# A change to a kernel

A Trainium2 kernel in Tile. Each change is traced through the code before it is run; then its result is given, and at the end why.

## The inputs

From the reference program:

~~~python
D_MODEL = 1024
BATCH = 1
SEQ = 1024
DEPTH = 2
GRID_W = 64
CTX_LEN = 256
HD = 64
D_A = D_MODEL // 2
D_B = D_MODEL - D_A
H_A = D_A // (2 * HD)
H_B = D_B // HD
QBLK = 128
WIN_R = 8
WIN_C = 16
ROPE_THETA = 10000.0
D_RNN = D_MODEL
N_RG_BLOCKS = 8
RG_BW = D_RNN // N_RG_BLOCKS
RG_C = 8.0
CONV_RNN = 4
D_FF = ((8 * D_MODEL // 3 + 127) // 128) * 128
CONV_FFN = 3
N_EVEN = (DEPTH + 1) // 2
N_ODD = DEPTH // 2
DEEPNORM_ALPHA = (2 * DEPTH) ** 0.25
DEEPNORM_BETA = (8 * DEPTH) ** -0.25
NORM_EPS = 1e-5
kernel_name = 'hybrid_diffattn_natten_rglru_dit'
_drawn_inputs = setup_inputs
def setup_inputs(seed: int = 0) -> dict:
    key = jax.random.key(seed)
    keys = list(jax.random.split(key, 40))
    f32 = jnp.float32
    def nrm(shape, scale):
        return jax.random.normal(keys.pop(), shape, f32) * scale
    u = jax.random.uniform(keys.pop(), (N_ODD, 2, D_RNN), f32, 0.81, 0.998)
    s = u ** (1.0 / RG_C)
    beta = DEEPNORM_BETA
    return {
        'x': nrm((BATCH, SEQ, D_MODEL), 1.0),
        'c': nrm((BATCH, D_MODEL), 1.0),
        'ctx': nrm((BATCH, CTX_LEN, D_MODEL), 1.0),
        'c_ctx': nrm((D_MODEL,), 1.0),
        'ada_w': nrm((DEPTH, D_MODEL, 6 * D_MODEL), 0.5 * D_MODEL ** -0.5),
        'ada_b': nrm((DEPTH, 6 * D_MODEL), 0.01),
        'ln1_g': 1.0 + nrm((DEPTH, D_MODEL), 0.02),
        'ln1_b': nrm((DEPTH, D_MODEL), 0.02),
        'ln2_g': 1.0 + nrm((DEPTH, D_MODEL), 0.02),
        'ln2_b': nrm((DEPTH, D_MODEL), 0.02),
        'ffn_w_up': nrm((DEPTH, D_MODEL, 2 * D_FF), D_MODEL ** -0.5),
        'ffn_conv_w': nrm((DEPTH, CONV_FFN, 2 * D_FF), CONV_FFN ** -0.5),
        'ffn_conv_b': nrm((DEPTH, 2 * D_FF), 0.01),
        'ffn_w_down': nrm((DEPTH, D_FF, D_MODEL), beta * D_FF ** -0.5),
        'att_w_in': nrm((N_EVEN, D_MODEL, 3 * (D_A + D_B)), D_MODEL ** -0.5),
        'att_w_out': nrm((N_EVEN, D_A + D_B, D_MODEL), beta * (D_A + D_B) ** -0.5),
        'diff_lq1': nrm((N_EVEN, HD), 0.1),
        'diff_lk1': nrm((N_EVEN, HD), 0.1),
        'diff_lq2': nrm((N_EVEN, HD), 0.1),
        'diff_lk2': nrm((N_EVEN, HD), 0.1),
        'diff_subln_g': 1.0 + nrm((N_EVEN, 2 * HD), 0.02),
        'na_rpb': nrm((N_EVEN, H_B, 2 * WIN_R - 1, 2 * WIN_C - 1), 0.02),
        'rnn_w_in': nrm((N_ODD, D_MODEL, 2 * D_RNN), D_MODEL ** -0.5),
        'rnn_conv_w': nrm((N_ODD, CONV_RNN, D_RNN), CONV_RNN ** -0.5),
        'rnn_conv_b': nrm((N_ODD, D_RNN), 0.01),
        'rg_a_param': jnp.log(s) - jnp.log1p(-s),
        'rg_wa': nrm((N_ODD, 2, N_RG_BLOCKS, RG_BW, RG_BW), RG_BW ** -0.5),
        'rg_ba': nrm((N_ODD, 2, N_RG_BLOCKS, RG_BW), 0.01),
        'rg_wx': nrm((N_ODD, 2, N_RG_BLOCKS, RG_BW, RG_BW), RG_BW ** -0.5),
        'rg_bx': nrm((N_ODD, 2, N_RG_BLOCKS, RG_BW), 0.01),
        'rnn_w_out': nrm((N_ODD, D_RNN, D_MODEL), beta * D_RNN ** -0.5),
    }
def setup_inputs(seed=0):
    import zlib
    import numpy as np
    out = dict(_drawn_inputs(seed))
    spreads = {}
    factors = {'ctx': 3.754,
     'ada_b': 5.01,
     'ffn_conv_b': 34.593,
     'diff_lq1': 8.0,
     'diff_lk1': 8.0,
     'diff_lq2': 8.0,
     'diff_lk2': 8.0,
     'diff_subln_g': 52.436,
     'na_rpb': 64.0,
     'rnn_conv_b': 8.0,
     'rg_ba': 64.0,
     'rg_bx': 64.0}
    for name, (base, spread) in spreads.items():
        noise = np.random.default_rng([zlib.crc32(name.encode()), seed]).standard_normal(out[name].shape)
        drawn = base * np.exp(spread * noise) if base else spread * noise
        out[name] = jnp.asarray(drawn.astype(out[name].dtype))
    for name, factor in factors.items():
        out[name] = (out[name] * factor).astype(out[name].dtype)
    return out
~~~

## The kernel

This version passes the check below. Parts that the changes do not touch are left out, as marked.

~~~python
# ... lines 1 to 4 stand in the diff
import concourse.tile as tile
from concourse import mybir
F32 = mybir.dt.float32
F32R = mybir.dt.float32r
AF = mybir.ActivationFunctionType
ALU = mybir.AluOpType
AX = mybir.AxisListType
PSUM = bass.MemoryType.PSUM
DRAM = bass.MemoryType.DRAM
P = 128
D = 1024
KD = D // P
TL = 1024
TC = 256
T = TL + TC
NT = T // P
NTL = TL // P
GW = 64
DFF = 2816
KF = DFF // P
# ... lines 25 to 32 left out
FINISH = "PPPPMMDD"
# ... lines 34 to 37 left out
C_END = C_RG + 48
class Kernel:
    def __init__(self, nc, tc, es, a):
        self.nc, self.tc, self.a, self.es = nc, tc, a, es
# ... lines 42 to 45 left out
        self.const = self.pool(es, "const", 1)
        self.ring = self.pool(es, "ring", 3)
        self.aring = None
        d = es.enter_context(tc.tile_pool(name="dram", bufs=1, space=DRAM))
        self.qk_s = [d.tile([P, T], F32, name=f"qk_s{i}", tag=f"qk_s{i}") for i in range(16)]
        self.v_s = d.tile([NT, P, D], F32, name="v_s", tag="v_s")
        self.att_s = d.tile([KD, P, T], F32, name="att_s", tag="att_s")
        self.g_s = d.tile([KF, P, T], F32, name="g_s", tag="g_s")
        self.x_s = [d.tile([NT, P, D], F32, name=f"x_s{i}", tag=f"x_s{i}") for i in range(3)]
        self.gate_s = d.tile([2, 2, KD, 2, P], F32, name="gate_s", tag="gate_s")
        self.r_s = d.tile([KD, P, TL], F32, name="r_s", tag="r_s")
    def pool(self, es, name, bufs, space=bass.MemoryType.SB, **kw):
        return es.enter_context(self.tc.tile_pool(name=name, bufs=bufs, space=space,
                                                  reuse_waits="tile", **kw))
# ... lines 60 to 65 left out
    def in_turn(self, key, first, last=None):
# ... lines 67 to 72 left out
    def split(self, raw, h, l, sub=None):
        self.cast = self.nc.scalar.copy(h, raw)
        (sub or self.nc.vector).tensor_sub(l, raw, h.bitcast(F32))
    def load_split(self, pool, src, shape, tag, rbufs, bufs, sub=None, cast=None):
        raw = pool.tile(shape, F32, name=tag + "r", tag=tag + "r", bufs=rbufs)
# ... lines 78 to 97 left out
    def setup(self):
# ... lines 99 to 103 left out
        self.s4 = c.tile([P, KD, 4], F32R, name="s4")
# ... lines 105 to 109 left out
        self.cv = c.tile([P, C_END], F32, name="cv")
# ... lines 111 to 134 left out
    def fold(self, i, l_ln, ln, l_mod, sh, sc, n=2):
# ... lines 136 to 139 left out
        A, B = self.modA[i][:, :, :n], self.modB[i][:, :, :n]
# ... lines 141 to 143 left out
    def ada(self, pool, jobs, b):
        nc = self.nc
        nr = max(2 if l == 0 or part < 2 else 1 for l, part in jobs)
        rows = pool.tile([P, nr, D], F32, name="c_rows")
        self.ld(rows, self.a["c_rows"][:nr].unsqueeze(0).to_broadcast([P, nr, D]))
        nc.scalar.activation(rows, rows, AF.Silu)
        bias = pool.tile([P, 2, 6, KD], F32, name="ada_b")
        self.ld(bias, self.a["ada_b"])
        for l, part in jobs:
            n = 2 if l == 0 or part < 2 else 1
            assert n <= nr
            sums = pool.tile([P, KD, 2], F32, name="sums", tag="sums", bufs=2)
            for k in range(KD):
                w = self.ring.tile([P, D], F32, name="wr", tag="wr")
                self.ld(w, self.a["ada_w"][l, part, k])
                for s in range(n):
                    out = w if s == n - 1 else self.banks(b, w=D)
                    nc.vector.scalar_tensor_tensor(out, w, 1.0, rows[:, s], op0=ALU.mult, op1=ALU.mult,
                                                   accum_out=sums[:, k, s:s + 1])
                if k < KD - 1:
                    yield
            nc.vector.scalar_tensor_tensor(
                self.modc[l][:, part, :, :n], sums[:, :, :n], 1.0 if part in (1, 4) else 0.0,
                bias[:, l, part].unsqueeze(2).to_broadcast([P, KD, n]), op0=ALU.add, op1=ALU.add)
            if part in (2, 5):
                row = (pool.tile([KD, 2, P], F32, name="row", tag="row") if n == 2 else
                       self.ln.tile([P, 512], F32, name="m", tag="m", bufs=2)[:KD, :2 * P].rearrange(
                           "k (s c) -> k s c", s=2))
                ps = self.bank()[:KD, :n * P]
                for s in range(n):
                    nc.tensor.transpose(ps[:, s * P:(s + 1) * P], self.modc[l][:, part, :, s], self.ident)
                nc.scalar.copy(row[:, :n], ps.rearrange("k (s c) -> k s c", s=n))
                self.st(self.gate_s[l, part // 3, :, :n], row[:, :n])
            yield
    def rows_to_channels(self, pool, ps, bias, dsts):
        nc = self.nc
        rows = pool.tile([5, 512], F32, name="ada_rows", tag="ada_rows", bufs=2)
        self.ld(rows[4:5], bias)
        nc.scalar.copy(rows[0:4], ps[0:4])
        pc = self.bank()
        for j in range(4):
            i = nc.tensor.matmul(pc[:, 2 * j:2 * j + 2], rows[:, j * P:(j + 1) * P],
# ... lines 186 to 189 left out
        for i, (dst, part) in enumerate(dsts):
            dst, src = dst.rearrange("p a b -> p (a b)"), pc[:, i * n:(i + 1) * n]
            if part in (1, 4):
# ... lines 193 to 195 left out
    def alloc_h(self, es, **kw):
        pool = self.pool(es, "h", 1, **kw)
        self.hh = pool.tile([P, KD, T], F32R, name="hh")
        self.hl = pool.tile([P, KD, T], F32R, name="hl")
    def alloc_q(self, es, ctx):
        pool = self.pool(es, "hq", 1, side="right")
        two = lambda name, w=(KD // 2, 512): tuple(pool.tile([P, *w], F32R, name=name + i) for i in "hl")
        self.q = {n: two(n) for n in ("b11", "b21", "b22")}
        self.hc = two("hc", (KD, TC)) if ctx else None
        self.es12 = ExitStack()
        p12 = self.pool(self.es12, "m12", 1, side="right")
        self.m12 = [p12.tile([P, 512], F32, name=f"m12{k}", tag=f"m12{k}") for k in range(KD // 2)]
    def modulate_q(self, ys, t0, fold):
        nc = self.nc
        half, s = t0 // 4, int(t0 >= NTL)
        n, c0 = len(ys) * P, t0 % 4 * P
        A, B = self.modA[fold], self.modB[fold]
        for k in range(KD):
            pt = self.bank()
            for i, y in enumerate(ys):
                nc.tensor.transpose(pt[:, i * P:(i + 1) * P], y[:, k * P:(k + 1) * P], self.ident)
            raw = half == 1 and k < KD // 2
            m = (self.m12[k][:, c0:c0 + n] if raw else
                 self.ln.tile([P, 512], F32, name="m", tag="m", bufs=2)[:, :n])
            nc.scalar.activation(m, pt[:, :n], AF.Identity, scale=A[:, k, s:s + 1], bias=B[:, k, s:s + 1])
            if not raw:
                q = (self.hc if s else self.q["b22" if half else "b21" if k >= KD // 2 else "b11"])
                h, l = (i[:, k if s else k % (KD // 2), c0:c0 + n] for i in q)
# ... lines 224 to 262 stand in the diff
            self.mm3(out, (w[0][:, k], w[1][:, k]),
                     (self.hh[:, k, c0:c0 + cn], self.hl[:, k, c0:c0 + cn]), k == 0, k == KD - 1)
            next(more, None)
    def qkv(self, esa):
        nc, a = self.nc, self.a
        with ExitStack() as es:
            pool = self.pool(es, "qkv", 1)
            hh, hl, m = self.hh, self.hl, self.modc[0]
            self.spare((7,))
            with ExitStack() as es1:
                vp = self.pool(es1, "vproj", 1)
                wv = []
                def w_v(half, k):
                    raw = self.ring.tile([P, 512], F32, name="wvr", tag="wr")
                    h = vp.tile([P, 512], F32R, name="wvh", tag=f"wvh{k}")
                    lo = vp.tile([P, 512], F32R, name="wvl", tag=f"wvl{k}")
                    self.ld(raw, a["w_v"][half, k])
                    self.split(raw, h, lo, nc.gpsimd)
                    wv.append((h, lo))
                def v_part(half, t, ps, ks):
                    sl = slice(t * P, (t + 1) * P)
                    for k in ks:
                        self.mm3(ps, (hh[:, k, sl], hl[:, k, sl]), wv[8 * half + k], k == 0,
                                 k == KD - 1)
                    if k == KD - 1:
                        v = vp.tile([P, 512], F32, name="v", tag="v", bufs=2)
                        nc.scalar.copy(v, ps)
                        self.st(self.v_s[t, :, half * 512:half * 512 + 512], v)
                self.ld_key, self.pe_key = "start", "start_pe"
                for q in range(4):
                    rows = self.banks(7)
                    for c in range(4):
                        raw = self.sets[0].tile([P, 2, 512], F32, name="ada_raw",
                                                tag=("kh0", "kh1", "kl0", "kl1", "v")[(4 * q + c) % 5])
                        w = [self.ring.tile([P, 2, 512], F32R, name="w" + i, tag="wq", bufs=6)
                             for i in "hl"]
                        self.ld(raw, a["ada0"][q, :, 2 * c:2 * c + 2])
                        n = 2 if q == 0 and c in (0, 3) else 1
                        for i in range(n):
                            sl = slice(i * 2 // n, (i + 1) * 2 // n)
                            self.split(raw[:, sl], w[0][:, sl], w[1][:, sl],
                                       nc.gpsimd if q and c % 2 == 0 else nc.vector)
                        for k, j in itertools.product(range(2), range(2)):
                            self.in_turn("start_pe", nc.tensor.matmul(
                                rows[0:4], self.s4[:, 2 * c + k], w[j][:, k],
                                start=c + k + j == 0, stop=c * k * j == 3))
                    if q:
                        for t in range(3):
                            v_part(0, t, self.banks(t), (2 * q - 1,))
                    self.rows_to_channels(pool, rows, a["ada0_b"][q:q + 1],
# ... lines 313 to 316 left out
                    for k in (2 * q, 2 * q + 1):
# ... lines 318 to 320 left out
                        for t0, tn in CHUNKS if k % 2 == 0 else ((0, TL), (TL, TC)):
                            t1, s = t0 + tn, int(t0 >= TL)
# ... lines 323 to 343 left out
            with ExitStack() as es1:
                qp = self.pool(es1, "qkproj", 1)
                more = self.ada(qp, [(0, p) for p in (2, 3, 4, 5)] + [(1, 0), (1, 1)], 0)
# ... lines 347 to 383 left out
    def heads(self, n, out, sub=None):
# ... lines 385 to 387 left out
        parts = []
        v = pool.tile([P, NT, P], F32, name="v", tag="v")
        out.append((parts, v))
        for m in range(2):
            rows = slice(m * 64, m * 64 + 64)
# ... lines 393 to 430 left out
    def attention(self):
        with ExitStack() as es:
# ... lines 433 to 435 left out
            units = [(d, h, b) for h in range(4) for b in range(NTL + 1)]
# ... lines 437 to 439 left out
            steps = [self.first] + [o.unit(*u) for o, *u in units[1:]]
# ... lines 441 to 448 left out
            def f(i, n=1):
                if due and due[0][0] <= i:
                    for _ in range(n):
                        if next(due[0][1], 0) == 0:
                            due.pop(0)
                            break
            for i in range(nd):
                last = i == nd - 1
# ... lines 457 to 501 left out
    def gates(self, pool, l, which, n):
        out = []
        for s in range(n):
            g = pool.tile([P, D], F32, name=f"g{s}")
            src = self.gate_s[l, which, :, s].unsqueeze(0)
            self.ld(g.rearrange("p (k c) -> p k c", k=KD), src.to_broadcast([P, KD, P]))
            out.append(g)
        return out
    def ln_vecs(self, pool, l, which):
        out = []
        for i in range(2):
            t_ = pool.tile([P, D], F32, name=f"lnv{i}")
            self.bcast_row(t_, self.a["lnv"][l * 4 + which * 2 + i:l * 4 + which * 2 + i + 1])
            out.append(t_)
        return out
    def ln_tile(self, pool, y, x, last):
        nc = self.nc
        s4 = pool.tile([P, 4], F32, name="s4", tag="s4", bufs=4)
        sm, nm, sq, rs = (s4[:, i:i + 1] for i in range(4))
# ... lines 521 to 525 left out
        if not last:
# ... lines 527 to 529 left out
    def modulate(self, ys, t0, fold):
        nc = self.nc
        s = 0 if t0 < NTL else 1
        n = len(ys) * P
        A, B = self.modA[fold], self.modB[fold]
        sl = slice(t0 * P, t0 * P + n)
        for k in range(KD):
# ... lines 537 to 539 left out
            m = self.ln.tile([P, 512], F32, name="m", tag="m", bufs=2)
            nc.scalar.activation(m[:, :n], pt[:, :n], AF.Identity, scale=A[:, k, s:s + 1],
                                 bias=B[:, k, s:s + 1])
            nc.vector.tensor_copy(self.hh[:, k, sl], m[:, :n])
            nc.vector.tensor_sub(self.hl[:, k, sl], m[:, :n], self.hh[:, k, sl].bitcast(F32))
            yield
    def spare(self, which):
        which = itertools.cycle(which)
        self.bank = lambda: self.banks(next(which))
    def banks(self, i, n=1, w=None):
        return self.pb[:, i * 512:i * 512 + (w or n * 512)]
    def proj_ln(self, src, w, nk, l, which, nt, x_in, x_out, nx, fold, sizes, more=(), held={},
                begun=None, early=False, quarters=False):
        nc = self.nc
        left = []
        with ExitStack() as es:
# ... lines 556 to 561 stand in the diff
                group, units = units[:size], units[size:]
                t0, t1 = group[0][0], group[-1][0] + 1
                n = (t1 - t0) * P
                acc = [self.banks(i) for i in range(size)]
                self.spare(range(min(size, 7), 8))
                steps = 0
                ready = []
                before = self.chain(left)
                self.pe_key = "pj_first" if which == 0 and (l == 0 or t0 == 0) else None
                for k in range(nk):
                    if k == nk - 1:
# ... lines 573 to 581 stand in the diff
                    if tail and t0 == 0:
                        ah, al = self.hh[:, k, :512], self.hl[:, k, :512]
                    else:
                        hl = (self.sets[0].tile([P, T], F32R, name="a", tag=("qs0", "kh0", "kl0")[k % 3])
                              if first else
                              self.aring.tile([P, T], F32R, name="a", tag=f"a{next(self.aslot)}"))
                        ah, al = hl[:, 0:512], hl[:, 512:1024]
                    if t0 == 0 and k in held:
                        ar = held[k]
                    else:
                        ar = (self.sets[0].tile([P, 512], F32, name="ar", tag=("qr", "kr", "v")[k % 3])
                              if first else
                              self.aring.tile([P, 512], F32, name="ar", tag="ar", bufs=3))
                        self.ld(ar[:, :n], src[k, :, t0 * P:t1 * P])
                    self.split(ar[:, :n], ah[:, :n], al[:, :n])
                    ready.append((k, ah, al, wh, wl))
                    if not units and nk - keep <= k < nk - 1:
                        continue
                    work = [(u, r) for r in ready for u in range(size)]
                    if len(ready) > 1:
                        work = [(u, r) for u in range(size) for r in ready]
                        self.pe_key = f"pj{l}{which}"
                    ready = []
                    for u, (kk, ah, al, wh, wl) in work:
                        if steps % 2 and steps > 1:
                            next(more, None)
                        t, half = group[u]
                        ts = slice((t - t0) * P, (t - t0 + 1) * P)
                        hs = slice(half * 512, half * 512 + 512)
                        self.mm3(acc[u], (ah[:, ts], al[:, ts]), (wh[:, hs], wl[:, hs]),
                                 kk == 0, kk == nk - 1)
                        steps += 1
                        if steps >= 8 and steps % 4 == 0:
                            next(before, None)
                self.pe_key = None
                for _ in before:
                    pass
                if begun and t0 == 0:
                    begun()
                full = [t for t, half in group if half == 1]
                last = lambda t: fold is None and FINISH[t] in "DM"
                sums = {}
                def norm(t):
                    x = pool.tile([P, D], F32, name="x", tag="x", bufs=3)
# ... lines 626 to 631 stand in the diff
                        nm, rs = sums[t]
                        for hs in halves:
                            nc.vector.scalar_tensor_tensor(y[:, hs], y[:, hs], nm, gb[0][:, hs],
                                                           op0=ALU.add, op1=ALU.mult)
                        if FINISH[t] == "M":
                            for hs in halves:
                                nc.scalar.mul(y[:, hs], y[:, hs], rs)
                                nc.gpsimd.tensor_add(y[:, hs], y[:, hs], gb[1][:, hs])
                            self.st(x_out[t], y)
                            return
                        for hs in halves:
                            nc.vector.scalar_tensor_tensor(y[:, hs], y[:, hs], rs, gb[1][:, hs],
                                                           op0=ALU.mult, op1=ALU.add)
                            self.st(x_out[t][:, hs], y[:, hs])
                        return
                    xn = pool.tile([P, D], F32, name="xn", tag="xn", bufs=2)
                    nc.gpsimd.tensor_mul(xn, y, gb[0])
                    nc.gpsimd.tensor_add(xn, xn, gb[1])
                    self.st(x_out[t], xn)
                for (t, half), o in zip(group, acc):
                    hs = slice(half * 512, half * 512 + 512)
                    if half == 0:
                        ys[t] = self.ln.tile([P, T], F32, name="y", tag=f"y{t % 5}")[:, :D]
                    nc.vector.tensor_mul(ys[t][:, hs], o, gt[t >= NTL][:, hs])
                    if half == 1 and not units:
                        norm(t)
# ... lines 658 to 668 stand in the diff
                if quarters:
                    for q in range(3):
# ... lines 671 to 682 stand in the diff
            for _ in left[0]:
                yield
            left.pop(0)
    def conv(self, c, u, cvw):
        nc, n = self.nc, u.shape[-1]
        nc.scalar.activation(c, u, AF.Identity, scale=cvw[:, 1:2], bias=cvw[:, 3:4])
        nc.vector.scalar_tensor_tensor(c[:, 1:], u[:, :n - 1], cvw[:, 0:1], c[:, 1:],
# ... lines 690 to 704 stand in the diff
                 self.aring.tile([P, T], F32R, name="aq", tag=f"a{i - 6}")[:, :D].rearrange(
                     "p (i k c) -> p i k c", i=2, k=half))
            self.split(x, w[:, 0], w[:, 1], sub)
            return w
        def tmp():
# ... lines 710 to 761 stand in the diff
                return t_
# ... lines 763 to 768 stand in the diff
                if i == "p1":
                    small[j, 1] = copy(A)
                elif i == "p2":
# ... lines 772 to 799 stand in the diff
                    self.st(self.g_s[j, :, :n], g[:, :n])
                    del made[j], making[j]
            for at, (j, i) in enumerate(seq):
                for jj, ii in seq[at:at + self.AHEAD]:
                    make(jj, wants(ii))
                A, B, C = (self.banks(3 * (j % 2) + b) for b in range(3))
                X = self.banks(6 + j % 2)
                w = made[j]
                self.pe_key = "up" if at < 4 else None
# ... lines 809 to 814 stand in the diff
                        p = w[("a11", "a12") [k // half] if i == "cg" else ("a21", "a22")[k // half]]
                        self.mm3(o, (p[:, 0, k % half], p[:, 1, k % half]),
# ... lines 817 to 832 stand in the diff
    def rnn(self, left):
        nc, a = self.nc, self.a
        left = self.chain(left)
        es = ExitStack()
        pool = self.pool(es, "rnn", 1)
        ap = self.cv[:, C_RG:C_RG + 16]
        t16 = lambda n: pool.tile([P, 16], F32, name=n)
        z, e, s, q, ac, cf, pcf = (t16(n) for n in ("z", "e", "s", "q", "ac", "cf", "pcf"))
# ... lines 841 to 856 left out
        big = lambda tag, bufs=1, w=T, dt=F32: pool.tile([P, w], dt, name=tag, tag=tag, bufs=bufs)
        px, py, pg = self.banks(0, w=T), self.banks(3, w=TL), self.banks(5, w=T)
# ... lines 859 to 861 left out
        def lane(i, n):
            j = {0: 0, 1: 1, 4: 2}.get(i)
            if j is not None and n % 2:
                return self.aring.tile([P, T], F32, name="lane", tag=f"a{j}")
            return self.ln.tile([P, T], F32, name="lane", tag=f"y{i}")
        def dve(ins):
            self.in_turn("rnn_dve", ins)
        def gelu(n):
            yg = lane(4, n)[:, :TL]
            turn(yg, py, AF.Gelu_apprx_tanh)
            return yg
        def gates(n, g, xs, x, yg):
            sg = [lane(i, n) for i in range(4)]
            tm = [big("tm", 2) for _ in range(2)]
            for i in range(4):
# ... lines 877 to 881 left out
                turn(sg[i], pg, AF.Sigmoid, bias=self.cv[:, col:col + 1])
# ... lines 883 to 925 left out
        more = iter(())
        held = {}
        self.pe_key = "rnn_pe"
        for n in range(KD):
# ... lines 930 to 937 left out
            else:
                next(more)
                for c0, cn in CHUNKS:
                    self.block(px[:, c0:c0 + cn], wx, c0, cn, between(more, c0 < TL, c0 == 0))
            rc = self.cv[:, C_RC + n * 5:C_RC + n * 5 + 5]
            xh, xl = big("xh", 1, T, F32R), big("xl", 1, T, F32R)
            x = big("x", 2)
            next(more, None)
            spans = (0, TL), (TL, T)
            for t0, t1 in spans:
                turn(x[:, t0:t1], px[:, t0:t1], AF.Identity, scale=rc[:, 2:3], bias=rc[:, 4:5])
            for t0, t1 in spans:
                for tap, sh in ((0, -2), (1, -1), (3, 1)):
                    lo, hi = max(t0, t0 - sh), min(t1, t1 - sh)
# ... lines 952 to 954 left out
            next(more, None)
# ... lines 956 to 960 left out
            for _ in more:
                pass
            raw = self.aring.tile([P, 512], F32, name="ar", tag="ar", bufs=3)
            g = [pool.tile([P, 4, P], F32R, name=f"wg{i}", tag=f"wg{i}") for i in range(2)]
            self.ld(raw, a["w_rg"][n].rearrange("p a b -> p (a b)"))
            self.split(raw.rearrange("p (a b) -> p a b", a=4), g[0], g[1], nc.gpsimd)
            more = gates(n, g, (xh, xl), x, gelu(n) if n == KD - 1 else None)
        self.pe_key = None
        def rest():
            with es:
                yield from more
        return rest(), held
    def run(self):
        a = self.a
        self.setup()
        esa = ExitStack()
        self.pb = self.pool(esa, "banks", 1, PSUM).tile([P, 8 * 512], F32, name="pb")
        es0 = ExitStack()
        self.sets = [self.pool(es0, "set0", 1, side="right")]
        with ExitStack() as es:
            with ExitStack() as es1:
                self.alloc_h(es1)
                self.qkv(es)
            self.sets.append(self.pool(es, "set1", 1))
            self.attention()
        self.aring = self.pool(esa, "aring", 1)
        self.aslot = itertools.cycle(range(3))
        self.wslot = itertools.cycle(range(9))
        self.ln = self.pool(esa, "ln", 1)
        esh = ExitStack()
# ... lines 991 to 999 stand in the diff
        es1 = ExitStack()
        self.alloc_h(es1, side="right")
        left = self.proj_ln(self.g_s, a["w_dn"][0], KF, 0, 1, NT, self.x_s[0], self.x_s[1], NTL, 1,
                            (6, 7, 7))
        more, held = self.rnn(left)
# ... lines 1005 to 1013 stand in the diff
class DiffAttention:
    def __init__(self, kn):
        self.kn = kn
        self.heads, self.outs = [], {}
        for _ in kn.heads(0, self.heads, kn.nc.vector):
            pass
        self.next = iter(())
    def ahead(self, h, b):
# ... lines 1022 to 1025 left out
        elif 1 < b < NTL:
            next(self.next, None)
    def unit(self, h, b):
        kn, nc = self.kn, self.kn.nc
        parts, v = self.heads[h]
        nt, n, nk, k0 = (1, T, NT, 0) if b < NTL else (2, TC, 2, NTL)
        small = lambda name, w: kn.pool_p.tile([P, w], F32, name=name, tag=name, bufs=4)
        nm, ss, rr, cf = small("nm", 4), small("ss", 4), small("rr", 4), small("cf", 2)
        ps, p = [], []
        for m in range(2):
            ps.append(kn.banks(3 * m, w=n * nt))
            if b < NTL:
                for c0, cn in CHUNKS:
                    kn.scores(ps[m][:, c0:c0 + cn], parts[m], b * P, c0, cn)
            else:
                for t in range(2):
                    kn.scores(ps[m][:, t * TC:(t + 1) * TC], parts[m], TL + t * P, TL, TC)
            kn.dve(nc.vector.tensor_reduce(
                nm[:, m * nt:(m + 1) * nt], ps[m].rearrange("p (t k) -> p t k", t=nt),
                axis=AX.X, op=ALU.max, negate=True))
            yield
        for m in range(2):
            p.append(kn.room()[:, :n * nt])
            for t in range(nt):
                j, sl = m * nt + t, slice(t * n, (t + 1) * n)
                kn.act(p[m][:, sl], ps[m][:, sl], AF.Exp, bias=nm[:, j:j + 1],
                       accum_out=ss[:, j:j + 1])
            if m == 1:
                kn.dve(nc.vector.reciprocal(rr[:, :2 * nt], ss[:, :2 * nt]))
                kn.dve(nc.vector.scalar_tensor_tensor(
                    cf[:, :nt], ss[:, :nt], kn.nlam, rr[:, nt:2 * nt], op0=ALU.mult, op1=ALU.mult))
            yield
        for c0, c1 in ((0, 512), (512, T)) if b < NTL else ((0, TC), (TC, 2 * TC)):
# ... lines 1059 to 1061 left out
            yield
# ... lines 1063 to 1091 left out
        pl, r = nc.gpsimd, rs[:, :nt]
        kn.pl(pl.tensor_scalar(r, r, 1.0 / P, EPS, op0=ALU.mult, op1=ALU.add))
        kn.pl(pl.tensor_tensor(r, r, kn.mhalf.to_broadcast([P, nt]), op=ALU.pow))
# ... lines 1095 to 1098 left out
class NatAttention:
# ... lines 1100 to 1105 left out
        self.slot, self.pair = 0, 4
        self.first = self.tables(0)
    def tables(self, pr):
        nc = self.kn.nc
        bt, bi = self.bias[pr] = [], []
        for m in range(2):
# ... lines 1112 to 1115 left out
            pl = self.kn.pl
# ... lines 1117 to 1133 left out
    def unit(self, pr, j, m):
        kn, nc, pool = self.kn, self.kn.nc, self.pool
        parts, v = self.heads[4 + pr]
        bt, bi = self.bias[pr]
        ps = kn.banks(self.slot, 2)
        self.slot = 2 - self.slot
# ... lines 1140 to 1201 left out
        seq = [(k, P, r0 // 2 + k) for k in range(4)] + [(4 + k, P, NTL + k) for k in range(2)]
# ... lines 1203 to 1219 left out
    lat, ctx = f["x"][0], f["ctx"][0]
# ... lines 1221 to 1245 left out
    ln = np.stack([np.stack([f["ln1_g"][l], f["ln1_b"][l], f["ln2_g"][l], f["ln2_b"][l]])
                   for l in range(2)])
# ... lines 1248 to 1261 left out
    up = low[:, :, np.maximum(np.arange(15) - 1, 0)]
# ... lines 1263 to 1271 left out
    t_ = np.arange(TL)
# ... lines 1273 to 1295 left out
~~~

## The check

Each version is built for the chip and then run in the instruction-level simulator with its race detector on. The run must end, and the outputs must be finite and agree with the reference within bounds. A version can fail by a data race, a semaphore race, a deadlock, NaN or inf, wrong values, a read of memory that it has not written, or a refusal by the build. The simulator fills memory that was never written with NaN and refuses most reads of bytes that still belong to an earlier tile. Tile gives a tile its slot at its first write; tiles of one tag take their slots in the order in which the code first writes them, while other ready work may be reordered; a deadlock over slots is found when the kernel is built.

## Change 1, to the kernel above

~~~diff
--- before.py
+++ after.py
@@ -1,4 +1,5 @@
 import itertools
+from functools import partial
 from contextlib import ExitStack
 import numpy as np
 import concourse.bass as bass
@@ -224,39 +225,53 @@
                 nc.vector.tensor_copy(h, m)
                 nc.vector.tensor_sub(l, m, h.bitcast(F32))
             yield
-    def sums(self):
-        nc = self.nc
+    def sums(self, es):
+        nc, K = self.nc, range(KD // 2)
         f = lambda ap: ap.bitcast(F32)
-        names = ("t1", "t2", "t3", "t4")
-        for n in names:
-            self.q[n] = ([], [])
-        tmp = lambda: self.aring.tile([P, 512], F32, name="tq", tag="ar", bufs=3)
-        for k in range(KD // 2):
-            last = k == KD // 2 - 1
-            (h11, l11), (h21, l21), (h22, l22) = ((i[:, k] for i in self.q[n]) for n in ("b11", "b21", "b22"))
-            t1, t2, t4 = tmp(), tmp(), tmp()
-            t3 = (self.ln.tile([P, 512], F32, name="m", tag="m", bufs=2) if last else self.m12[k])
-            nc.vector.tensor_add(t1, f(h11), f(l11))
-            nc.vector.tensor_sub(t1, self.m12[k], t1)
-            nc.gpsimd.tensor_add(t2, f(h22), f(l22))
-            nc.gpsimd.tensor_sub(t3, t2, self.m12[k])
-            if last:
-                self.es12.close()
-                self.pool_q2 = self.pool(self.es_q, "hq2", 1, side="right")
-            yield
-            for n, t in zip(names, (t1, t2, t3, t4)):
-                pool = self.pool_q2 if last and n in ("t3", "t4") else self.pool_q
-                o = pool.tile([P, 2, 512], F32R, name=n, tag=f"{n}{k}")
-                if n == "t2":
-                    nc.vector.tensor_sub(t2, t2, t1)
-                if n == "t4":
-                    nc.gpsimd.tensor_add(t4, f(h21), f(l21))
-                    nc.gpsimd.tensor_sub(t4, t4, t2)
-                self.split(t, o[:, 0], o[:, 1], nc.vector if n in ("t1", "t2") else nc.gpsimd)
-                for i in range(2):
-                    self.q[n][i].append(o[:, i])
-                if n != "t1":
-                    yield
+        part = lambda n, k: tuple(f(i[:, k]) for i in self.q[n])
+        es_t = ExitStack()
+        pool = self.pool(es, "hq1", 1)
+        tiles = {(n, k): pool.tile([P, 2, 512], F32R, name=n, tag=f"{n}{k}")
+                 for n in ("t1", "t2", "t3", "t4") for k in K if n != "t4" or k < 2}
+        pool_t = self.pool(es_t, "tq", 1)
+        tmp = lambda: pool_t.tile([P, 512], F32, name="tq", tag="tq", bufs=2)
+        def parts(n, k, t, sub):
+            o = tiles[n, k]
+            self.split(t, o[:, 0], o[:, 1], sub)
+        def t2(k):
+            t, (h, l) = tmp(), part("b11", k)
+            nc.vector.tensor_add(t, self.m12[k], h)
+            nc.vector.tensor_add(t, t, l)
+            parts("t2", k, t, nc.vector)
+            return t
+        def t4(k, t):
+            h, l = part("b21", k)
+            nc.vector.tensor_sub(t, h, t)
+            nc.vector.tensor_add(t, t, l)
+            parts("t4", k, t, nc.gpsimd if k % 2 else nc.vector)
+        for k in K:
+            t, (h, l) = tmp(), part("b11", k)
+            nc.vector.tensor_sub(t, self.m12[k], h)
+            nc.vector.tensor_sub(t, t, l)
+            parts("t1", k, t, nc.vector)
+            t, (h, l) = self.m12[k], part("b22", k)
+            nc.gpsimd.tensor_sub(t, h, t)
+            nc.gpsimd.tensor_add(t, t, l)
+        ts = [t2(0), t2(1)]
+        for k in K:
+            parts("t3", k, self.m12[k], nc.gpsimd)
+        t4(0, ts[0])
+        ts.append(t2(2))
+        t4(1, ts[1])
+        ts.append(t2(3))
+        self.es12.close()
+        pool = self.pool(es, "hq2", 1, side="right")
+        for k in (2, 3):
+            tiles["t4", k] = pool.tile([P, 2, 512], F32R, name="t4", tag=f"t4{k}")
+            t4(k, ts[k])
+        es_t.close()
+        for n in ("t1", "t2", "t3", "t4"):
+            self.q[n] = tuple([tiles[n, k][:, i] for k in K] for i in range(2))
     def block(self, out, w, c0, cn, more=()):
         more = iter(more)
         for k in range(KD):
@@ -556,6 +571,7 @@
             tail, more = more, iter(more)
             units = [(t, half) for t in range(nt) for half in range(2)]
             pool = gt = gb = None
+            es_rows = ExitStack()
             ys, late = {}, []
             keep = KEEP_LAST if fold is None else KEEP
             for size in sizes:
@@ -573,9 +589,10 @@
                         for _ in more:
                             pass
                     if gt is None and k == (nk - 1 if tail else 0):
-                        pool = self.pool(es, "pj", 1)
+                        pool = self.pool(es_rows, "pj", 1)
                         gt = self.gates(pool, l, which, 1 + (nt > NTL))
-                        gb = self.ln_vecs(pool, l, which)
+                        if fold is None:
+                            gb = self.ln_vecs(pool, l, which)
                     wh, wl = self.weight(w[k], (P, D), nc.vector if k % 2 else nc.gpsimd,
                                          nc.vector if k % 2 == 0 else None)
                     first = early and t0 == 0
@@ -626,6 +643,8 @@
                     self.ld(x, x_in[t])
                     sums[t] = self.ln_tile(pool, ys[t], x, last(t))
                 def rows(t):
+                    nonlocal gb
+                    gb = gb or self.ln_vecs(pool, l, which)
                     y = ys[t]
                     if last(t):
                         halves = [slice(i * 512, i * 512 + 512) for i in range(2)]
@@ -658,11 +677,16 @@
                 if units:
                     for t in full:
                         norm(t)
-                for t in late:
-                    rows(t)
+                if not quarters:
+                    for t in late:
+                        rows(t)
                 for t in full:
                     if t < nx:
-                        if fold is not None and len(units) == sizes[-1] and t + 5 >= nt:
+                        if quarters and not units:
+                            late.append(partial(rows, t))
+                        elif quarters:
+                            rows(t)
+                        elif fold is not None and len(units) == sizes[-1] and t + 5 >= nt:
                             late.append(t)
                         else:
                             rows(t)
@@ -671,12 +695,17 @@
                         part = [t for t in full if t // 4 == q]
                         if part:
                             left.append(self.modulate_q([ys[t] for t in part], part[0], fold))
-                        if NTL - 1 in part:
-                            left.append(self.sums())
                 elif fold is not None:
                     for part in ([t for t in full if t < NTL], [t for t in full if t >= NTL]):
                         if part:
                             left.append(self.modulate([ys[t] for t in part], part[0], fold))
+            def rest():
+                for f in late:
+                    f()
+                es_rows.close()
+            if quarters:
+                return left, rest
+            es_rows.close()
         return left
     def chain(self, left):
         while left:
@@ -690,15 +719,17 @@
                                        op0=ALU.mult, op1=ALU.add)
         nc.vector.scalar_tensor_tensor(c[:, :n - 1], u[:, 1:], cvw[:, 2:3], c[:, :n - 1],
                                        op0=ALU.mult, op1=ALU.add)
-    def quarters(self, j, l, ctx):
+    def quarters(self, j, l, order):
         nc, half = self.nc, KD // 2
-        raw = []
-        for part in range(2):
+        have = {}
+        def load(part):
             r = self.ring.tile([P, KD, P], F32, name="wr", tag="wr")
             self.ld(r, self.a["w_up"][l, part * KF + j])
-            raw.append(r)
+            have[f"a{part + 1}1"], have[f"a{part + 1}2"] = r[:, :half], r[:, half:]
+        load(0)
+        if j > 1:
+            load(1)
         yield
-        (a11, a12), (a21, a22) = ((r[:, :half], r[:, half:]) for r in raw)
         def parts(x, sub):
             i = next(self.wslot)
             w = (self.ring.tile([P, 2, half, P], F32R, name="wq", tag="wq", bufs=6) if i < 6 else
@@ -710,52 +741,59 @@
             return self.aring.tile([P, 512], F32, name="sq", tag="ar", bufs=3).rearrange(
                 "p (k c) -> p k c", k=half)
         pl, dve = nc.gpsimd, nc.vector
-        yield "a11", parts(a11, dve)
-        yield "a12", parts(a12, dve)
-        s1, s2 = tmp(), tmp()
-        pl.tensor_add(s1, a21, a22)
-        pl.tensor_sub(s2, s1, a11)
-        yield "s2", parts(s2, pl)
-        yield "s1", parts(s1, pl)
-        s3 = tmp()
-        pl.tensor_sub(s3, a11, a21)
-        yield "s3", parts(s3, pl)
-        s4 = tmp()
-        pl.tensor_sub(s4, a12, s2)
-        yield "s4", parts(s4, pl)
-        yield "a22", parts(a22, dve)
-        if ctx:
-            yield "a21", parts(a21, dve)
+        made = {"s1": ("a21", "a22", pl.tensor_add), "s2": ("s1", "a11", pl.tensor_sub),
+                "s3": ("a11", "a21", pl.tensor_sub), "s4": ("a12", "s2", pl.tensor_sub)}
+        def get(n):
+            if n not in have and n[0] == "a":
+                load(1)
+            if n not in have:
+                x, y, op = made[n]
+                x, y = get(x), get(y)
+                have[n] = tmp()
+                op(have[n], x, y)
+            return have[n]
+        for n in order:
+            yield n, parts(get(n), dve if n[0] == "a" else pl)
     SEVEN = {"p1": ("a11", "b11"), "p2": ("a12", "b21"), "p6": ("s2", "t2"), "p5": ("s1", "t1"),
              "p7": ("s3", "t3"), "p3": ("s4", "b22"), "p4": ("a22", "t4")}
     AHEAD = 4
-    def ffn_up(self, l, nt, left, jobs=()):
+    def ffn_up(self, l, nt, left, rows, lanes, jobs=()):
         nc, a = self.nc, self.a
         ctx, n = nt > NTL, nt * P
         left = self.chain(left)
         half = KD // 2
-        steps = [("p1",), ("p2",)] + [("cg",)] * ctx + [(p,) for p in ("p6", "p5", "p7", "p3", "p4")]
-        steps = [i[0] for i in steps + [("cv",)] * ctx]
-        seq = [(0, i) for i in steps[:2]] + [(1, i) for i in steps[:2]]
-        seq += [(j, i) for j in range(KF) for i in (steps if j > 1 else steps[2:])]
+        cg, cv = (["cg"], ["cv"]) if ctx else ([], [])
+        early = [(j, i) for j in range(2) for i in ("p1", "p2")]
+        soon = (0,) if ctx else (0, 1)
+        seq = early + [(j, "p3") for j in soon] + [(j, i) for j in range(2) for i in cg]
+        seq += [(j, i) for j in range(2)
+                for i in (["p5", "p6", "p7", "p4"] if j in soon else ["p6", "p5", "p7", "p3", "p4"]) + cv]
+        seq += [(j, i) for j in range(2, KF)
+                for i in ["p1", "p2"] + cg + ["p6", "p5", "p7", "p3", "p4"] + cv]
+        end = "cv" if ctx else "p4"
         wants = lambda i: {"cg": ("a11", "a12"), "cv": ("a21", "a22")}.get(i) or self.SEVEN[i][:1]
         with ExitStack() as es:
-            self.es_q = es
-            self.pool_q = self.pool(es, "hq1", 1)
-            pool = self.pool(es, "up", 1)
             self.spare((6, 7))
-            more = self.ada(pool, jobs, 6) if jobs else iter(())
+            more = iter(())
             making, made = {}, {}
             u, c, small = {}, {}, {}
             def make(j, names):
                 if j not in making:
-                    making[j], made[j] = self.quarters(j, l, ctx), {}
+                    order = [w for jj, i in seq if jj == j for w in wants(i)]
+                    if j in soon:
+                        order[order.index("s4"):order.index("s4")] = ["s1", "s2"]
+                        if not ctx and j == 0:
+                            order = ["a11", "a12", "s1", "s2", "s3", "s4", "a22"]
+                    making[j], made[j] = self.quarters(j, l, list(dict.fromkeys(order))), {}
                     next(making[j])
                 while not all(i in made[j] for i in names):
                     k, w = next(making[j])
                     made[j][k] = w
+                if j == 0 and not ctx and "s4" in names:
+                    for k, w in making[j]:
+                        made[j][k] = w
             def lane(i):
-                return self.ln.tile([P, T], F32, name="lane", tag=f"y{i}")
+                return self.ln.tile([P, T], F32, name="lane", tag=f"y{lanes[i]}")
             def copy(ps):
                 t_ = self.ln.tile([P, 512], F32, name="m", tag="m", bufs=2)
                 nc.scalar.copy(t_, ps)
@@ -763,6 +801,13 @@
             def chan(j, part):
                 at = C_FC + (l * 44 + part * KF + j) * 4
                 return self.cv[:, at:at + 4]
+            def gate(j):
+                if not ctx or j < 2:
+                    c[j, 0] = lane(3)
+                if ctx and j < 2:
+                    self.conv(c[j, 0][:, TL:], self.banks(6 + j % 2)[:, :TC], chan(j, 0))
+                self.conv(c[j, 0][:, :TL], u[j, 0][:, :TL], chan(j, 0))
+                nc.scalar.activation(c[j, 0][:, :n], c[j, 0][:, :n], AF.Gelu_apprx_tanh)
             def finish(j, i):
                 A, B, C = (self.banks(3 * (j % 2) + b) for b in range(3))
                 X = self.banks(6 + j % 2)
@@ -772,28 +817,32 @@
                     u[j, 0] = lane(j % 2)
                     nc.vector.tensor_add(u[j, 0][:, :512], B, small.pop((j, 1)))
                 elif i == "cg":
-                    c[j, 0] = lane(3)
-                    self.conv(c[j, 0][:, TL:], X[:, :TC], chan(j, 0))
+                    if j > 1:
+                        c[j, 0] = lane(3)
+                        self.conv(c[j, 0][:, TL:], X[:, :TC], chan(j, 0))
                 elif i == "p6":
                     small[j, 2] = copy(A)
+                    if j in soon:
+                        t_ = small.pop((j, 2))
+                        nc.vector.tensor_add(t_, B, t_)
+                        nc.vector.tensor_add(u[j, 0][:, 512:TL], C, t_)
+                        gate(j)
                 elif i == "p5":
-                    small[j, 5] = copy(C)
+                    small[j, 5] = copy(B if j in soon else C)
                 elif i == "p7":
                     u[j, 1] = lane(2)
                     nc.vector.tensor_add(u[j, 1][:, 512:TL], A, small.pop((j, 5)))
                 elif i == "p3":
-                    nc.vector.tensor_add(u[j, 0][:, 512:TL], C, small.pop((j, 2)))
-                    if not ctx:
-                        c[j, 0] = lane(3)
-                    self.conv(c[j, 0][:, :TL], u[j, 0][:, :TL], chan(j, 0))
-                    nc.scalar.activation(c[j, 0][:, :n], c[j, 0][:, :n], AF.Gelu_apprx_tanh)
+                    if j not in soon:
+                        nc.vector.tensor_add(u[j, 0][:, 512:TL], C, small.pop((j, 2)))
+                        gate(j)
                 elif i == "p4":
                     nc.scalar.copy(u[j, 1][:, :512], A)
                     c[j, 1] = lane(4)
                     self.conv(c[j, 1][:, :TL], u[j, 1][:, :TL], chan(j, 1))
                 elif i == "cv":
                     self.conv(c[j, 1][:, TL:], X[:, TC:], chan(j, 1))
-                if i == steps[-1]:
+                if i == end:
                     g = u.pop((j, 0))
                     nc.vector.tensor_mul(g[:, :n], c.pop((j, 0))[:, :n], c.pop((j, 1))[:, :n])
                     u.pop((j, 1))
@@ -809,6 +858,11 @@
                 if at == 4:
                     for _ in left:
                         pass
+                    rows()
+                if at == 4 + len(soon):
+                    self.sums(es)
+                    if jobs:
+                        more = self.ada(self.pool(es, "up", 1), jobs, 6)
                 if i in ("cg", "cv"):
                     o = X[:, :TC] if i == "cg" else X[:, TC:]
                     for k in range(KD):
@@ -817,16 +871,19 @@
                                  (self.hc[0][:, k], self.hc[1][:, k]), k == 0, k == KD - 1)
                 else:
                     o = {"p1": A, "p6": A, "p7": A, "p4": A, "p2": B, "p5": C, "p3": C}[i]
+                    if j in soon and i == "p5":
+                        o = B
                     wn, hn = self.SEVEN[i]
                     p, h = w[wn], self.q[hn]
+                    begins = i in ("p1", "p2", "p5") or j in soon and i == "p3"
                     for k in range(half):
                         hk = [x[:, k] if hn[0] == "b" else x[k] for x in h]
                         self.mm3(o, (p[:, 0, k], p[:, 1, k]), hk,
-                                 k == 0 and i in ("p1", "p2", "p5"), k == half - 1, skip_group_check=True)
+                                 k == 0 and begins, k == half - 1, skip_group_check=True)
                         if at < 4 and at + k:
                             next(left, None)
                 finish(j, i)
-                if at >= 14 and i not in ("cg", "cv"):
+                if at >= 24 and i not in ("cg", "cv"):
                     next(more, None)
             for _ in more:
                 pass
@@ -991,9 +1048,9 @@
         def begun():
             es0.close()
             self.alloc_q(esh, True)
-        left = self.proj_ln(self.att_s, a["w_ao"], KD, 0, 0, NT, a["x"], self.x_s[0], NT, 0, (5, 5, 5, 5),
+        left, rest = self.proj_ln(self.att_s, a["w_ao"], KD, 0, 0, NT, a["x"], self.x_s[0], NT, 0, (5, 5, 5, 5),
                             begun=begun, early=True, quarters=True)
-        self.ffn_up(0, NT, left, [(1, p) for p in range(2, 6)])
+        self.ffn_up(0, NT, left, rest, (0, 1, 2, 3, 4), [(1, p) for p in range(2, 6)])
         esh.close()
         self.fold(1, 0, 2, 1, 0, 1)
         self.fold(2, 1, 0, 1, 3, 4, 1)
@@ -1005,9 +1062,9 @@
         def begun():
             es1.close()
             self.alloc_q(esh, False)
-        left = self.proj_ln(self.r_s, a["w_ro"], KD, 1, 0, NTL, self.x_s[1], self.x_s[2], NTL, 2,
+        left, rest = self.proj_ln(self.r_s, a["w_ro"], KD, 1, 0, NTL, self.x_s[1], self.x_s[2], NTL, 2,
                             (5, 6, 5), more, held, begun=begun, quarters=True)
-        self.ffn_up(1, NTL, left)
+        self.ffn_up(1, NTL, left, rest, (3, 4, 0, 1, 2))
         esh.close()
         self.proj_ln(self.g_s, a["w_dn"][1], KF, 1, 1, NTL, self.x_s[2], a["out"], NTL, None, (8, 8))
         esa.close()
~~~

### Trace

1. The diff, in order.
- Import of `partial`.
- `sums(es)` is rewritten: pool `hq1` (14 tiles), transient `tq` (bufs=2), `m12` overwritten in place, `hq2` for t4 of k=2,3.
- `proj_ln`: pool `pj` moves to `es_rows`; `gb` loads lazily when `fold` is set; with `quarters` the last rows are deferred to a returned `rest`.
- `quarters`: order comes from the caller, second raw half loads lazily.
- `ffn_up`: new `seq`, `lanes`, early p3 into bank C, p5 into bank B for `soon`, `gate`; `rows()` at step 4, `sums` at 4+len(soon), `ada` from step 24.
- `run`: two callers unpack `left, rest`.

2. `sums` algebra. Let m = b12. t1 = m − b11. Then `m12[k]` becomes b22 − b12, which is t3. `t2` adds b11 to it, so b22 − b12 + b11, equal to the old b22 − t1. `t4` is b21 − t2. All four agree with the old text. The vector read of `m12[k]` for t1 precedes the gpsimd overwrite in code, so a tracked write-after-read orders them.

3. Do two `tq` slots suffice? Four t1 tiles live one at a time. Then t2(0), t2(1) are live; `t4(0, ts[0])` ends the first before `t2(2)` writes; `t4(1, ts[1])` ends the second before `t2(3)`. The last two end in the k=2,3 loop, ahead of `es_t.close()`. Never three.

4. `m12` is last read by t2(3), and t3's four splits come earlier; `es12.close()` follows. `hq2` holds 2 × 4096 B = 8 KiB, exactly the size of four 2 KiB m12 tiles. `hq1` is 14 × 4 KiB as before. `tq` (4 KiB) stands where `up` later opens, and `up` alone has a 4 KiB `rows`. No growth.

5. Pool order: `pj` closes in `rest()` at step 4; `hq1` opens at step 5 (l=0) or 6 (l=1). The stack is respected. `rows` declares `nonlocal gb`, bound in `proj_ln`; with `fold` None `gb` is loaded eagerly for the FINISH paths. The deferred rows take the `xn` path and do not read `sums[t]`, since `last(t)` is false.

6. Do early lanes overwrite rows not yet finished? l=0: the last five of 20 units are t7 half 1, t8, t9, so the deferred y tags are y2, y3, y4; the early `u[j,0]` use lanes 0, 1 = y0, y1, held by t5, t6, whose `rows` ran in the previous group and whose modulation was drained by `before`. l=1: sizes 5, 6, 5 leave t5, t6, t7 = y0, y1, y2; lanes (3,4,0,1,2) give y3, y4 early. Lanes 2 to 4 are first written after `rows()`. Closed.

7. PSUM for a `soon` j: p1 in A (copied), p2 in B (read into u), p3 in C with start, p5 in B with start, p6 accumulates on A. Then u[512:] = C + (B + A) = p3 + p5 + (p1+p6), as before. p7 accumulates on A and adds the copied p5; p4 accumulates again. By the Trainium skill's PSUM page a start clears the bits of its whole bank, and no other start falls in bank A between p1 and p4. For j=1 in l=0, not `soon`, p5 starts C and p3 accumulates there, as before. Each new vector add has one PSUM operand, which that page allows.

8. Bank X: with ctx, cg of j=0 and j=1 fills columns 0..255 of banks 6 and 7 at steps 5 and 6, read in `gate` at steps 8 (p6) and 15 (p3). Could `self.bank()` overwrite them? `left` is drained at step 4, `rows` and `sums` take no bank in the printed lines, and `ada` first advances at step 24. cv of j=0 starts at step 11, after the read; a start clears bits, not data.

9. Weight slots, l=0 (nine in rotation). Step 0 makes a11, a12 of both j (#1–4); step 1 makes s1, s2, s4 (#5–7); step 6 s3 (#8); step 7 a22 (#9). Step 8 makes a21 (#10) over a11_0, last read by cg at step 5. #11 (step 9) follows a12_0, also step 5; #12 and #13 follow j=1's pair, last read at 6; #14 follows s1_0 (step 7); #18 at step 16 follows a22_0 (cv, step 11). Sound.

10. Weight slots, l=1. Step 1 makes s1, s2, s3, s4, a22 of j=0 (#5–9). Step 2 makes s1, s2, s4 of j=1 (#10–12). #12 takes the place of #3 = a11_1, read by p1 at step 2 itself, coded after this write. Is that a deadlock? The p1 matmuls of j=1 need a11_1, b11 and bank 3; none depends on s4_1. The blocked write waits for a release that other ready work supplies, and the key "up" puts nothing of s4_1 ahead of it. No cycle. #13 (step 9) follows a12_1 (step 3); #15 (step 11) follows s2_0 (step 7).

11. Raw `wr` tiles, three slots. l=0: j0 part 0, j1 part 0, j0 part 1; j1 part 1 comes at step 9, after j0's reads end at step 8. l=1: it comes at step 2, and the drain `for k, w in making[j]` has emitted all j=0 reads at step 1. At step 24 two raws of j=3 plus one `ada` tile make three, j=2's being finished.

12. `sq` scratch, three: s1 ends after s2 and its own split; then s2, s3, s4 at most. `m`, two: p5's copy plus p6's short copy for `soon`; early on, p1's copy plus one `modulate_q` tile. Both fit.

13. Order of data: p1 and p2 need b11, b21 from the first half, drained earlier; p3 needs b22, complete when `left` is emptied at step 4. t tiles first appear at p5, after `sums`. Lines of `weight` and `bcast_row` are left out; nothing printed turns on them.

14. Forecast: no fault found. The riskiest access is the write of s4_1 in l=1 over a11_1; the independence of p1's matmuls closes it. A slot cycle would be the likeliest miss.

Verdict before the run: it passes the check (chance of passing: 80 in 100).

### Result

The version passed the check.

## Why change 1 passed

A near version deadlocked:

~~~text
DeadlockException: Deadlock detected!
Tile wr_18326 (needed by I-18327, InstDMACopy from kernel.py::62) is waiting for a slot of tag 'wr' (without tag= or offset=, a tile's tag is its name) of pool 'ring' (bufs=3); all of that tag's slots are held by wr_18314, wr_18316, wr_18324.
If the tiles on a line above must be live at the same time, raise bufs= for their tag or give some of them another tag.
  line 1340, in kernel: with tile.TileContext(nc, schedule_with_timeline_sim=True) as tc:
~~~

From that version to this one:

~~~diff
--- before.py
+++ after.py
@@ -722,11 +722,13 @@
     def quarters(self, j, l, order):
         nc, half = self.nc, KD // 2
-        raw = []
-        for part in range(2):
+        have = {}
+        def load(part):
             r = self.ring.tile([P, KD, P], F32, name="wr", tag="wr")
             self.ld(r, self.a["w_up"][l, part * KF + j])
-            raw.append(r)
+            have[f"a{part + 1}1"], have[f"a{part + 1}2"] = r[:, :half], r[:, half:]
+        load(0)
+        if j > 1:
+            load(1)
         yield
-        (a11, a12), (a21, a22) = ((r[:, :half], r[:, half:]) for r in raw)
         def parts(x, sub):
             i = next(self.wslot)
@@ -740,8 +742,9 @@
                 "p (k c) -> p k c", k=half)
         pl, dve = nc.gpsimd, nc.vector
-        have = {"a11": a11, "a12": a12, "a21": a21, "a22": a22}
         made = {"s1": ("a21", "a22", pl.tensor_add), "s2": ("s1", "a11", pl.tensor_sub),
                 "s3": ("a11", "a21", pl.tensor_sub), "s4": ("a12", "s2", pl.tensor_sub)}
         def get(n):
+            if n not in have and n[0] == "a":
+                load(1)
             if n not in have:
                 x, y, op = made[n]
@@ -780,4 +783,6 @@
                     if j in soon:
                         order[order.index("s4"):order.index("s4")] = ["s1", "s2"]
+                        if not ctx and j == 0:
+                            order = ["a11", "a12", "s1", "s2", "s3", "s4", "a22"]
                     making[j], made[j] = self.quarters(j, l, list(dict.fromkeys(order))), {}
                     next(making[j])
@@ -785,4 +790,7 @@
                     k, w = next(making[j])
                     made[j][k] = w
+                if j == 0 and not ctx and "s4" in names:
+                    for k, w in making[j]:
+                        made[j][k] = w
             def lane(i):
                 return self.ln.tile([P, T], F32, name="lane", tag=f"y{lanes[i]}")
~~~

The tightest place is tag `wr` of pool `ring`, with three slots for four raw tiles of j=0 and j=1.

The near version loaded both halves in `for part in range(2)` at step 0. The message fits: three holders, a DMA needing a fourth. Which layer it was is not printed; layer 1 is likely. There `soon` is (0, 1), so step 2 makes s1, s2 and s4 of j=1 for its early p3, and s1 reads the unloaded half. The first slot of j=0 comes free only after s3 of j=0, coded at step 5, and the second only after a22, coded at step 6. The scratch tile of s3, tag `ar`, is first written after that of j=1's s1, and tiles of one tag are first written in code order, so the wait closes on itself.

The kernel before the change also asked for four tiles, but it coded all of j=0's remaining parts before any s part of j=1.

Here `if n not in have and n[0] == "a":` delays the second load, and `if j == 0 and not ctx and "s4" in names:` drains j=0 at step 1, before j=1's second half is asked for at step 2. With ctx that half comes at step 9, after j=0's last read at step 8. The rule is the stated Tile order; the message shows only the full tag.

On a chip. No chip run of this version is shown, and a pass in the simulator leaves that open.

The trace in hindsight. The forecast was right. Step 11 decided it: it places j=1's second half after j=0's reads in both layers, at step 9 and at step 2, and cites the drain loop. The pass also settles step 10's doubt over s4 of j=1 replacing a11 of j=1. That step tested the matmuls of p1 but not the `next(left, None)` work interleaved with them. Step 14 named that write as the riskiest; the near run points to the `wr` tiles of step 11 instead. Step 13 named `weight` and `bcast_row` as left out and rested nothing on them.

To carry over. When a change moves one item's derived tiles ahead of another's under shared tags, list the raw tiles live at that point. Check that some holder's last read is coded before the first use of the load waiting for its slot.
